# A change to a kernel

A Trainium2 kernel in raw Bass. Each change is traced through the code before it is run; then its result is given, and at the end why.

## The inputs

From the reference program:

~~~python
D_MODEL = 1024
BATCH = 1
SEQ = 256
DEPTH = 2
N_MIXERS = 2
N_GLA_LAYERS = (DEPTH + 1) // 2
N_ATTN_LAYERS = DEPTH // 2
GRID_W = 64
GLA_HEADS = 4
GLA_KEY_DIM = D_MODEL // 2
GLA_VAL_DIM = D_MODEL
GLA_DK = GLA_KEY_DIM // GLA_HEADS
GLA_DV = GLA_VAL_DIM // GLA_HEADS
GLA_GATE_RANK = 16
GLA_GATE_NORMALIZER = 16.0
GLA_CHUNK = 64
GLA_IN_DIM = 2 * GLA_KEY_DIM + 2 * GLA_VAL_DIM + 2 * GLA_GATE_RANK
ATTN_HEAD_DIM = 128
ATTN_Q_HEADS = D_MODEL // ATTN_HEAD_DIM
ATTN_KV_HEADS = 2
ATTN_GROUP = ATTN_Q_HEADS // ATTN_KV_HEADS
ATTN_QKV_DIM = (ATTN_Q_HEADS + 2 * ATTN_KV_HEADS) * ATTN_HEAD_DIM
QUERY_BLOCK = 128
ROPE_THETA = 10000.0
ROPE_PAIRS_PER_AXIS = ATTN_HEAD_DIM // 4
D_FF = 2816
CONV_WIDTH = 3
NORM_EPS = 1e-6
N_A = (DEPTH + 1) // 2
N_B = DEPTH // 2
WIDTH = 3 * D_MODEL // 2
LRU_HEADS = 12
LRU_BLOCK = WIDTH // LRU_HEADS
CONV_A = 4
CONV_B = 3
LRU_C = 8.0
_drawn_inputs = setup_inputs
def setup_inputs(seed=0):
    out = dict(first_inputs(seed))
    for name, value in second_inputs(seed + 1).items():
        if name != "x":
            out[name + "_2"] = value
    return out
def setup_inputs(seed=0):
    import zlib
    import numpy as np
    out = dict(_drawn_inputs(seed))
    spreads = {}
    factors = {'norm_mix': 3.498,
     'norm_ffn': 4.679,
     'gla_norm': 7.648,
     'attn_q_norm': 8.0,
     'attn_k_norm': 8.0,
     'ffn_b_conv': 4.774,
     'norm_g_2': 3.184,
     'a_conv_b_2': 9.587,
     'a_gate_b_2': 33.029,
     'final_g_2': 8.026}
    for name, (base, spread) in spreads.items():
        noise = np.random.default_rng([zlib.crc32(name.encode()), seed]).standard_normal(out[name].shape)
        drawn = base * np.exp(spread * noise) if base else spread * noise
        out[name] = __import__('jax').numpy.asarray(drawn.astype(out[name].dtype))
    for name, factor in factors.items():
        out[name] = (out[name] * factor).astype(out[name].dtype)
    return out
~~~

## The kernel

This version passes the check below. Parts that the changes do not touch are left out, as marked.

~~~python
import math
from contextlib import ExitStack
import numpy as np
import concourse.bass as bass
from concourse import mybir
P = 128
D = 1024
S = 256
T = S // P
KC = D // P
EPS = 1e-6
GLA_HEADS, GLA_DK, GLA_DV, GLA_RANK, CHUNK = 4, 128, 256, 16, 64
GLA_KEYS = GLA_HEADS * GLA_DK
# ... lines 14 to 24 left out
LRU_ITERS = LRU_HEADS // 2
# ... lines 26 to 32 left out
U_LRU = U_FFN[1] + FFN_UNITS
U_SC = U_LRU + 3 * LRU_ITERS
UNITS = U_SC + 3 * SC_ITERS
def sc_half(u):
    n = u - U_SC
# ... lines 38 to 42 left out
C_LCONV = C_GB + 2 * GLA_HEADS
# ... lines 44 to 49 left out
def generations():
    g, f, first, full = 0, 0, {}, {}
    stages = [("rank", 1, 1), ("q", 2, 0), ("k", 2, 0), ("z", 0, 4),
              ("att", 2 * GLA_HEADS, 2 * GLA_HEADS), ("o", 0, 2 * T), ("ffn0", 0, 0),
# ... lines 54 to 56 left out
        first[name], full[name] = g, f + 1
# ... lines 58 to 60 left out
def lru_plan():
# ... lines 62 to 67 left out
    assert u == U_SC
# ... lines 69 to 75 left out
def sc_unit(e, k):
    return up_unit(U_SC, e, k) - (e == SC_ITERS - 1)
# ... lines 78 to 96 left out
RANKS = COPIES * 2 * GLA_RANK
STEP_FFN = [0, FFN_ITERS]
STEP_LRU = 2 * FFN_ITERS
STEP_SC = STEP_LRU + LRU_ITERS + 1
SUM_FFN = [0, 2 * FFN_ITERS - 1]
SUM_SC = 2 * (2 * FFN_ITERS - 1)
RMS = {"mix0": 0, "gla": 2, "k": 4, "q": 5}
ROOTS = ["ffn0", "mix1", "ffn1", "lru", "sc", "final"]
SUMS = {"mix0": 0, "gla": 4, "ffn0": 6, "mix1": 10, "ffn1": 14, "lru": 18, "sc": 22, "final": 26}
class Chain:
    def __init__(self, eng, sem):
        self.eng, self.sem, self.n, self.per, self.i = eng, sem, 0, 0, 0
    def mark(self, ins):
        ins.then_inc(self.sem, 1)
        self.n += 1
    def wait(self):
        self.eng.wait_ge(self.sem, self.n + self.per * self.i)
    def enter(self, per, i):
        self.per, self.i, self.start = per, i, self.n
    def leave(self, trips):
        assert self.n - self.start == self.per, (self.n - self.start, self.per)
        self.n, self.per, self.i = self.start + self.per * trips, 0, 0
def two_block_kernel(nc, x_in, stream, par_in, row_in, wr_in, gup_in, gatew_in, rope_in, out):
    f32, f32r, u32 = mybir.dt.float32, mybir.dt.float32r, mybir.dt.uint32
    ALU, ACT, AX = mybir.AluOpType, mybir.ActivationFunctionType, mybir.AxisListType
    ctx = ExitStack()
    with ctx:
        def sem(name):
            return ctx.enter_context(nc.semaphore(name))
        top = (nc.sbuf_base + 63) // 64 * 64
        def put(name, shape, dt=f32, at=None):
            nonlocal top
            offset = top if at is None else at
            if at is None:
                top += (4 * int(np.prod(shape[1:])) + 63) // 64 * 64
            return nc.alloc_sbuf_tensor_at(name, shape, dt, offset=offset)
        raw = put("raw", [P, RAW, UNIT])
        w_hi = put("w_hi", [P, RING, UNIT], f32r)
        w_lo = put("w_lo", [P, RING, UNIT], f32r)
        x = put("x", [P, T, D])
        hh = put("hh", [P, KC, 2, S], f32r)
        h_hi, h_lo = hh[:, :, 0, :], hh[:, :, 1, :]
        par = put("par", [P, N_PAR])
        row = put("row", [P, N_ROW])
        wr = put("wr", [P, KC, 2 * GLA_RANK])
        gup = put("gup", [RANKS, 2, GLA_KEYS], f32r)
        rope = put("rope", [P, T, 2, HD])
        ident = put("ident", [P, P])
        causal = put("causal", [P, T, P])
        chunk_on = put("chunk_on", [P, S])
        power = put("power", [P, 20])
        rt = put("rt", [RANKS, S], f32r)
        half_mean = put("half_mean", [P, T])
        root = put("root", [P, (T + 1) * len(ROOTS)])
        stat, mean, rstd = (put(n, [P, 20]) for n in ("stat", "mean", "rstd"))
        sp4, sp8, lam_e, lam_s, lam_q, lam_p = (put(n, [P, LRU_HEADS]) for n in ("sp4", "sp8", "lam_e", "lam_s", "lam_q", "lam_p"))
        xn_at = top
        xn = put("xn", [P, T, D])
        a_hi = put("a_hi", [P, 2, 2, S], f32r)
        a_lo = put("a_lo", [P, 2, 2, S], f32r)
        stage_at = top
        gatew_at = nc.sbuf_usable_end // 64 * 64 - 4 * LRU_HEADS * 2 * P
        gatew = put("gatew", [P, LRU_HEADS, 2 * P], at=gatew_at)
        def stage(at, end, *buffers):
            made = []
            for name, shape in buffers:
                made.append(put(name, shape, at=at))
                at += (4 * int(np.prod(shape[1:])) + 31) // 32 * 32
            assert at <= end, (buffers[0][0], at - end)
            return made
        sbuf_end = nc.sbuf_usable_end
        v, qT, kT, la = stage(stage_at, sbuf_end, ("v", [P, T, D]), ("qT", [P, GLA_HEADS, S]),
                              ("kT", [P, GLA_HEADS, S]), ("la", [P, 2, GLA_HEADS, S]))
        wr_hi = put("wr_hi", [P, KC, RANKS], f32r, at=stage_at)
# ... lines 171 to 179 stand in the diff
        qT2, qr, kv, kr, kT2, nb, sm, mx, early = stage(
            stage_at, sbuf_end, ("qT2", [P, Q_HEADS, S]), ("qr", [P, T, D]), ("kv", [P, T, 2 * KV_HEADS * HD]),
            ("kr", [P, T, KV_HEADS * HD]), ("kT2", [P, KV_HEADS, S]),
            ("nb", [P, 2, 2]), ("sm", [P, 2, 2]), ("mx", [P, 2, 2]), ("early", [P, 1]))
        tabs, rtmp = stage(xn_at + 8 * D, stage_at, ("tabs", [P, 2, 2, T, HD]), ("rtmp", [P, D]))
        sq = put("sq", [P, D], at=xn_at)
        pt = put("pt", [P, 2, 2, S], at=xn_at)
        kn = put("kn", [P, T, KV_HEADS * HD], at=xn_at + 4 * D + 2 * D)
        pm = put("pm", [P, 2, 2, S], at=xn_at + 4 * D)
        xc, gg, rg, ig, ug, iu = stage(stage_at, gatew_at, *((n, [P, 2, S]) for n in ("xc", "gg", "rg", "ig", "ug", "iu")))
        xb, sgate, su, aa = stage(xn_at, xn_at + 4 * T * D, *((n, [P, 2, S]) for n in ("xb", "sgate", "su", "aa")))
        yy, actl = ig, iu
        pp, ct, sgs, ys, acts = stage(stage_at, gatew_at, *((n, [P, S]) for n in ("pp", "ct", "sgs", "ys", "acts")))
        ring = ctx.enter_context(nc.psum_tensor("ring", [P, 4, 512], f32))
        acc = ctx.enter_context(nc.psum_tensor("acc", [P, T, D], f32))
        x_loaded = [sem(f"x_loaded{t}") for t in range(T)]
        consts_loaded, gatew_loaded = sem("consts_loaded"), sem("gatew_loaded")
        rows_loaded = sem("rows_loaded")
        bank_done = sem("bank_done")
        half_added = sem("half_added")
        gup_loaded, gup_hi_ready, gup_ready = (sem(n) for n in ("gup_loaded", "gup_hi_ready", "gup_ready"))
        wr_hi_ready, wr_lo_ready = sem("wr_hi_ready"), sem("wr_lo_ready")
        raw_loaded = [sem(f"raw_loaded{s}") for s in range(RAW)]
        hi_split = sem("hi_split")
        lo_split = sem("lo_split")
        used = sem("used")
        filled = sem("filled")
        ring_free = sem("ring_free")
        acc_free = [sem(f"acc_free{t}") for t in range(T)]
        sumsq = sem("sumsq")
        head_sumsq = sem("head_sumsq")
        rms_ready = sem("rms_ready")
        half_ready, root_ready, inverse_ready = sem("half_ready"), sem("root_ready"), sem("inverse_ready")
        final_inverse, weighted = sem("final_inverse"), sem("weighted")
        xn_ready = sem("xn_ready")
        xn_front = sem("xn_front")
        x_turned = sem("x_turned")
        h_front = sem("h_front")
        h_hi_ready = sem("h_hi_ready")
        h_lo_ready = sem("h_lo_ready")
        heads_hi_ready = sem("heads_hi_ready")
        made = sem("made")
        tables_ready = sem("tables_ready")
        z_read = sem("z_read")
        z_abs, soft_ready, scan_ready = sem("z_abs"), sem("soft_ready"), sem("scan_ready")
        dd_ready, exps_ready, prod_ready = sem("dd_ready"), sem("exps_ready"), sem("prod_ready")
        v_ready, sg_ready = sem("v_ready"), sem("sg_ready")
        taps_ready = sem("taps_ready")
        gate_ready = sem("gate_ready")
        act_ready = sem("act_ready")
        a_hi_ready, a_lo_ready = sem("a_hi_ready"), sem("a_lo_ready")
        q_tile = sem("q_tile")
        q_read = sem("q_read")
        sq_ready, roped = sem("sq_ready"), sem("roped")
        k_turned, kT_taken, q_turned, qT_taken = (sem(n) for n in ("k_turned", "kT_taken", "q_turned", "qT_taken"))
        qT_front = sem("qT_front")
        nb_ready, exp_ready = sem("nb_ready"), sem("exp_ready")
        scores_ready = sem("scores_ready")
        probs_ready = sem("probs_ready")
        probs_turned = sem("probs_turned")
        pt_ready = sem("pt_ready")
        o_ready, o_free = sem("o_ready"), sem("o_free")
        lam_ready, sp4_ready = sem("lam_ready"), sem("sp4_ready")
        ri_ready, tanh_ready, decay_ready, sqrt_ready = (sem(n) for n in ("ri_ready", "tanh_ready", "decay_ready", "sqrt_ready"))
        cross_ready, summed = sem("cross_ready"), sem("summed")
        ffn_conv = sem("ffn_conv")
        pp_ready = sem("pp_ready")
        branch_free = sem("branch_free")
        conv_ready = sem("conv_ready")
        gate_free = sem("gate_free")
        branch_crossed, gate_crossed, gate_summed = sem("branch_crossed"), sem("gate_crossed"), sem("gate_summed")
        branch_used = sem("branch_used")
        out_ready, out_stored = [sem(f"out_ready{n}") for n in range(2 * T)], sem("out_stored")
        act_own, dve_own, pool_own = sem("act_own"), sem("dve_own"), sem("pool_own")
# ... lines 254 to 273 left out
        def _(sp):
# ... lines 275 to 304 left out
            loads(first, U_SC + 2)
            with sp.Fori(0, SC_ITERS - 3) as i:
                for k in range(RAW):
                    sp.wait_ge(lo_split, RAW * i + U_SC + 2 + k - RAW + 1)
                    load(U_SC + 2 + k, i, half=k == 2)
            for u in range(U_SC + 2 + RAW * (SC_ITERS - 3), UNITS):
                sp.wait_ge(lo_split, u - RAW + 1)
                load(u, half=sc_half(u))
            for t, half in ((0, 1), (0, 0), (1, 1), (1, 0)):
                at = slice(half * 512, (half + 1) * 512)
# ... lines 315 to 318 left out
        def _(pool):
# ... lines 320 to 326 left out
            own.mark(nc.gpsimd.memset(chunk_on[:, :], 1.0))
# ... lines 328 to 330 left out
            nc.gpsimd.affine_select(out=chunk_on[:, :].rearrange("p (c n) -> p c n", n=CHUNK),
                                    in_=chunk_on[:, :].rearrange("p (c n) -> p c n", n=CHUNK),
                                    compare_op=ALU.is_gt, fill=0.0, base=0,
                                    pattern=[[0, S // CHUNK], [1, CHUNK]], channel_multiplier=0).then_inc(made, 1)
            def rms(first, n, width, by=1.0):
                own.mark(nc.gpsimd.tensor_scalar(mean[:, first:first + n], stat[:, first:first + n],
                                                 by / width, by * EPS, ALU.mult, ALU.add))
# ... lines 338 to 340 left out
            def rms_of_x(name):
                for t in range(T):
                    pool.wait_ge(sumsq, SUMS[name] + 2 * t + 1)
                    part = nc.gpsimd.tensor_scalar(half_mean[:, t:t + 1], stat[:, 2 * t:2 * t + 1], EPS, None, ALU.add)
# ... lines 345 to 350 left out
                    own.mark(nc.gpsimd.tensor_tensor(mean[:, t:t + 1], stat[:, 2 * t + 1:2 * t + 2], half_mean[:, t:t + 1], ALU.add))
# ... lines 352 to 356 left out
            for t in range(T):
                pool.wait_ge(sumsq, SUMS["gla"] + t + 1)
                rms(GLA_HEADS * t, GLA_HEADS, GLA_DV)
# ... lines 360 to 383 left out
        def _(act):
            own = Chain(act, act_own)
            def split(u, i=0, half=False):
                n = UNIT // 2 if half else UNIT
                act.wait_ge(raw_loaded[u % RAW], 16 * (u // RAW + 1) + 16 * (RING // RAW) * i)
                if u >= RING:
                    act.wait_ge(used, u - RING + 1 + RING * i)
                nc.scalar.activation(w_hi[:, u % RING, 0:n], raw[:, u % RAW, 0:n], ACT.Copy).then_inc(hi_split, 1)
# ... lines 392 to 394 left out
            def sums(t, name, halves=(0, 1)):
                for half in halves:
                    if name != "mix0":
                        act.wait_ge(*((half_added, T * LAYERS.index(name) + t + 1), (acc_free[t], FREED[name]))[half])
                    at = slice(half * 512, (half + 1) * 512)
# ... lines 400 to 460 left out
            for d in range(2):
                for b in range(2):
                    act.wait_ge(filled, FULL["z"] + 2 * d + b)
                    for k in range(2):
                        h = 2 * b + k
                        c = C_GB + GLA_HEADS * d + h
                        last = nc.scalar.activation(lt[:, d, h, :], z_of(d, h), ACT.Abs, bias=par[:, c:c + 1])
# ... lines 468 to 471 left out
            for d in range(2):
                own.mark(nc.scalar.activation(lt[:, d, :, :], lt[:, d, :, :], ACT.Exp, scale=-1.0))
            own.wait()
            for d in range(2):
                nc.scalar.activation(lt[:, d, :, :], lt[:, d, :, :], ACT.Ln, bias=1.0).then_inc(soft_ready, 1)
            for u in range(5, 9):
                split(u)
            def exps(h):
# ... lines 480 to 482 left out
                nc.scalar.activation(ep[:, :, :], la[:, :, h, :], ACT.Exp, scale=1.0 / GATE_NORM).then_inc(exps_ready, 1)
                nc.scalar.activation(en[:, :, :], la[:, :, h, :], ACT.Exp, scale=-1.0 / GATE_NORM).then_inc(exps_ready, 1)
                nc.scalar.activation(ed[:, :, :], dd[:, :, :], ACT.Exp, scale=1.0 / GATE_NORM).then_inc(exps_ready, 1)
# ... lines 486 to 490 left out
            for h in range(1, GLA_HEADS):
# ... lines 492 to 498 left out
            for t in range(T):
                if t == 1:
                    split(16)
                for h in range(GLA_HEADS):
                    if h % 2 == 0:
                        act.wait_ge(filled, FULL["o"] + 2 * t + h // 2)
                    c = GLA_HEADS * t + h
                    last = nc.scalar.activation(xn[:, t, h * GLA_DV:(h + 1) * GLA_DV], o_of(t, h), ACT.Square, accum_out=stat[:, c:c + 1])
                    own.mark(last) if h < GLA_HEADS - 1 else last.then_inc(sumsq, 1)
# ... lines 508 to 565 left out
            def squares(t, half):
# ... lines 567 to 575 left out
                at = slice(half * 512, (half + 1) * 512)
# ... lines 577 to 675 left out
                own.wait()
                if e == 0:
                    act.wait_ge(sp4_ready, 1)
                for k in range(2):
                    h = 2 * e + k
                    nc.scalar.activation(ug[:, k, :], rg[:, k, :], ACT.Tanh, scale=sp4[:, h:h + 1]).then_inc(tanh_ready, 1)
            def lru_taps(j):
                if j:
                    act.wait_ge(branch_used, j)
                act.wait_ge(branch_free, j + 1)
                for k in range(2):
                    c = C_LCONV + 5 * (2 * j + k)
                    last = nc.scalar.activation(xc[:, k, :], xb[:, k, :], ACT.Identity,
                                                scale=par[:, c + 3:c + 4], bias=par[:, c + 4:c + 5])
                last.then_inc(taps_ready, 1)
            def decays(e):
                for k in range(2):
                    h = 2 * e + k
                    nc.scalar.activation(aa[:, k, :], rg[:, k, :], ACT.Exp, scale=sp8[:, h:h + 1]).then_inc(decay_ready, 1)
            def roots(e, parts=(slice(0, 2),)):
                act.wait_ge(tanh_ready, 2 * e + 2)
                for k in parts:
                    nc.scalar.activation(su[:, k, :], ug[:, k, :], ACT.Sqrt).then_inc(sqrt_ready, 1)
            def gated(j):
                act.wait_ge(used, LRU_UNIT["g", j] + 1)
                if j == 0:
                    nc.scalar.activation(gg[:, :, :], ring[:, 2:4, S:2 * S], ACT.Copy).then_inc(gate_crossed, 1)
                    act.wait_ge(gate_summed, 1)
                    gate = gg[:, :, :]
                else:
                    act.wait_ge(gate_free, j)
                    gate = ring[:, GATE_BANK, :].rearrange("p (k s) -> p k s", k=2)
                nc.scalar.activation(sgate[:, :, :], gate, ACT.Sigmoid).then_inc(gate_ready, 1)
            def act_high(e):
                act.wait_ge(act_ready, STEP_LRU + e + 1)
                act.wait_ge(used, LRU_UNIT["d", e - 2] + 1 if e >= 2 else U_LRU)
                nc.scalar.activation(a_hi[:, e % 2, :, :], actl[:, :, :], ACT.Copy).then_inc(a_hi_ready, 1)
            for j in range(LRU_ITERS):
                e, plan = j - 1, LRU_AHEAD[j]
                branch_taken(j)
                if j:
                    gates(e)
                    tanhs(e)
                lru_taps(j)
                if j:
                    decays(e)
                    roots(e)
                if j < 2:
                    gated(j)
                for u in plan[0]:
                    split(u)
                if j >= 2:
                    gated(j)
                for u in plan[1]:
                    split(u)
                if j == LRU_ITERS - 1:
                    last_gates(j)
                elif j:
                    act_high(e)
                for u in plan[2]:
                    split(u)
            e = LRU_ITERS - 1
            tanhs(e)
            decays(e)
            roots(e, (0, 1))
            for plan in LRU_AHEAD[LRU_ITERS]:
                for u in plan:
                    split(u)
            for k in range(2):
                act.wait_ge(act_ready, STEP_LRU + e + k + 1)
                if k == 0:
                    act.wait_ge(used, LRU_UNIT["d", e - 2] + 1)
                nc.scalar.activation(a_hi[:, e % 2, k, :], actl[:, k, :], ACT.Copy).then_inc(a_hi_ready, 1)
# ... lines 749 to 758 stand in the diff
                nc.scalar.activation(ct[:, :], pp[:, :], ACT.Identity, scale=par[:, bass.ds(c + 2, 1)], bias=0.0).then_inc(taps_ready, 1)
                if first:
                    split(U_SC + 5 + 3 * e, i, half=sc_half(U_SC + 5 + 3 * e))
                if splits:
                    crossed(sc_unit(e, 1) + 1 + 6 * i, 1)
                    act.wait_ge(summed, SUM_SC + 2 * e + 2 + 4 * i)
                    gate = usum[:, 1, 1, :]
                else:
                    act.wait_ge(used, sc_unit(e, 1) + 1)
                    gate = ring[:, 2, S:2 * S]
                nc.scalar.activation(sgs[:, :], gate, ACT.Silu).then_inc(gate_ready, 1)
                act.wait_ge(act_ready, STEP_SC + e + 1 + 2 * i)
                if splits:
                    act.wait_ge(used, U_SC + 3 * e - 1 + 6 * i)
                nc.scalar.activation(a_hi[:, e % 2, 0 if splits else 1, :], acts[:, :], ACT.Copy).then_inc(a_hi_ready, 1)
                for k in range(1, splits):
                    split(U_SC + 5 + 3 * e + k, i, half=sc_half(U_SC + 5 + 3 * e + k))
            sc_step(0, first=True)
            with act.Fori(0, (SC_ITERS - 6) // 2) as i:
                for e in (1, 2):
                    sc_step(e, i)
            for e in range(SC_ITERS - 5, SC_ITERS - 2):
                sc_step(e)
            sc_step(SC_ITERS - 2, splits=1)
            sc_step(SC_ITERS - 1, splits=0)
            root_table("final")
            def scaled(t, half):
                at = slice(half * 512, (half + 1) * 512)
                act.wait_ge(final_inverse, t + 1)
                act.wait_ge(weighted, T * t + 1)
                nc.scalar.activation(xn[:, t, at], xn[:, t, at], ACT.Copy, scale=rstd[:, t:t + 1]).then_inc(out_ready[2 * t + half], 1)
            sums(0, "final")
            rooted("final", 0)
            sums(1, "final", (0,))
            scaled(0, 0)
            sums(1, "final", (1,))
            rooted("final", 1)
            scaled(1, 0)
        @block.vector
        def _(dve):
            own = Chain(dve, dve_own)
            def split(u, i=0, half=False):
                n = UNIT // 2 if half else UNIT
                dve.wait_ge(hi_split, u + 1 + RING * i)
                nc.vector.tensor_tensor(w_lo[:, u % RING, 0:n], raw[:, u % RAW, 0:n], w_hi[:, u % RING, 0:n].bitcast(f32),
                                        ALU.subtract).then_inc(lo_split, 1)
            def split_half(u, half):
                at = slice(half * UNIT // 2, (half + 1) * UNIT // 2)
                dve.wait_ge(hi_split, u + 1)
                last = nc.vector.tensor_tensor(w_lo[:, u % RING, at], raw[:, u % RAW, at], w_hi[:, u % RING, at].bitcast(f32), ALU.subtract)
                own.mark(last) if half == 0 else last.then_inc(lo_split, 1)
            def inverted(name, t):
                n = T * ROOTS.index(name) + t
                dve.wait_ge(root_ready, n + 1)
                last = nc.vector.reciprocal(rstd[:, t:t + 1], root[:, n:n + 1])
                if (name, t) == ("sc", 0):
                    last.then_inc(inverse_ready, 1)
                    dve.wait_ge(inverse_ready, 1)
                elif name == "final":
                    last.then_inc(final_inverse, 1)
                    dve.wait_ge(final_inverse, t + 1)
                else:
                    own.mark(last)
                    own.wait()
            def normed(name, t, half):
                if name in ROOTS:
                    if half == 0:
                        inverted(name, t)
                else:
                    dve.wait_ge(rms_ready, RMS[name] + t + 1)
                at = slice(half * 512, (half + 1) * 512)
                nc.vector.tensor_scalar(xn[:, t, at], x[:, t, at], rstd[:, t:t + 1], None, ALU.mult).then_inc(xn_ready, 1)
            def front(name, t=0, b=0):
# ... lines 832 to 849 left out
            def low_of(name, t, b):
# ... lines 851 to 854 left out
                for kc in range(4 * b, 4 * b + 4):
                    c = C_GAMMA[name] + kc
                    part = slice(t * P, (t + 1) * P)
# ... lines 858 to 861 left out
            def residual(layer, units, t, halves=(0, 1)):
                for half in halves:
# ... lines 864 to 867 left out
                    at = slice(half * 512, (half + 1) * 512)
                    nc.vector.tensor_tensor(x[:, t, at], acc[:, t, at], x[:, t, at], ALU.add).then_inc(
# ... lines 870 to 898 left out
            def summing(units, k):
                dve.wait_ge(cross_ready, units)
                nc.vector.tensor_tensor(usum[:, k, :, :], ring[:, 2 * k:2 * k + 2, 0:S], usum[:, k, :, :],
                                        ALU.add).then_inc(summed, 1)
            def two(bank):
                return ring[:, bank % 4, :].rearrange("p (k s) -> p k s", k=2)
            for t in range(T):
                dve.wait_ge(x_loaded[t], 16)
                for half in range(2):
                    normed("mix0", t, half)
                if t == 0:
                    dve.wait_ge(consts_loaded, 16 * N_CONSTS)
                    front("mix0", 0)
            for b in range(2):
                front("mix0", 1, b)
            low("mix0")
            dve.wait_ge(wr_hi_ready, 1)
            nc.vector.tensor_tensor(copies(wr_lo), wr[:, :, :].unsqueeze(2).to_broadcast([P, KC, COPIES, 2 * GLA_RANK]),
                                    copies(wr_hi).bitcast(f32), ALU.subtract).then_inc(wr_lo_ready, 1)
            split(0)
            split(1)
            dve.wait_ge(filled, FULL["rank"])
            lower = slice(2 * GLA_RANK, 4 * GLA_RANK)
            own.mark(nc.vector.tensor_copy(rt[:, :], ring[0:RANKS, GEN["rank"] % 4, 0:S]))
            own.wait()
            nc.vector.tensor_tensor(rt[lower, :], ring[lower, GEN["rank"] % 4, 0:S], rt[lower, :].bitcast(f32),
                                    ALU.subtract).then_inc(ring_free, 1)
            dve.wait_ge(gup_hi_ready, 1)
            lower = slice(4 * GLA_RANK, RANKS)
            nc.vector.tensor_tensor(gup[lower, :, :], gup_raw[lower, :, :], gup[lower, :, :].bitcast(f32),
                                    ALU.subtract).then_inc(gup_ready, 1)
            def evicted(n):
                if n < 2:
                    dve.wait_ge(used, U_Q + n + 1)
                    nc.vector.tensor_scalar(qT[:, 2 * n:2 * n + 2, :], two(GEN["q"] + n), GLA_DK ** -0.5, None,
                                            ALU.mult).then_inc(ring_free, 1)
                else:
                    dve.wait_ge(used, U_Q + n + 1)
                    nc.vector.tensor_copy(kT[:, 2 * n - 4:2 * n - 2, :], two(GEN["q"] + n)).then_inc(ring_free, 1)
            split(2)
            evicted(0)
            split(3)
            evicted(1)
            for d in range(2):
                for b in range(2):
                    dve.wait_ge(z_abs, 2 * d + b + 1)
                    for k in range(2):
                        h = 2 * b + k
                        c = C_GB + GLA_HEADS * d + h
                        last = nc.vector.tensor_scalar(la[:, d, h, :], z_of(d, h), par[:, c:c + 1], 0.0, ALU.add, ALU.min)
                        own.mark(last) if k == 0 else last.then_inc(z_read, 1)
            evicted(2)
            split(4)
            dve.wait_ge(lam_ready, 1)
            own.mark(nc.vector.tensor_scalar(lam_q[:, :], lam_e[:, :], 2.0, None, ALU.add))
            own.wait()
            own.mark(nc.vector.reciprocal(lam_p[:, :], lam_q[:, :]))
            own.wait()
            own.mark(nc.vector.tensor_tensor(lam_s[:, :], lam_e[:, :], lam_p[:, :], ALU.mult))
            own.wait()
            own.mark(nc.vector.tensor_tensor(lam_q[:, :], lam_s[:, :], lam_s[:, :], ALU.mult))
            own.mark(nc.vector.memset(lam_p[:, :], 1.0 / 17))
            for n in (15, 13, 11, 9, 7, 5, 3, 1):
                own.wait()
                own.mark(nc.vector.tensor_tensor(lam_p[:, :], lam_p[:, :], lam_q[:, :], ALU.mult))
                own.wait()
                own.mark(nc.vector.tensor_scalar(lam_p[:, :], lam_p[:, :], 1.0 / n, None, ALU.add))
            own.wait()
            own.mark(nc.vector.tensor_tensor(lam_p[:, :], lam_p[:, :], lam_s[:, :], ALU.mult))
            own.mark(nc.vector.tensor_scalar(lam_q[:, :], par[:, C_LAM:C_LAM + LRU_HEADS], -1.0, 0.0, ALU.mult, ALU.max))
            own.wait()
            own.mark(nc.vector.scalar_tensor_tensor(out=lam_p[:, :], in0=lam_p[:, :], scalar=2.0, in1=lam_q[:, :],
                                                    op0=ALU.mult, op1=ALU.add))
            own.wait()
            own.mark(nc.vector.tensor_scalar(sp8[:, :], lam_p[:, :], -LRU_C, None, ALU.mult))
            nc.vector.tensor_scalar(sp4[:, :], lam_p[:, :], LRU_C / 2, None, ALU.mult).then_inc(sp4_ready, 1)
            split(5)
# ... lines 976 to 994 stand in the diff
                    end = by_chunk[:, :, CHUNK - 1:CHUNK] if d == 0 else by_chunk[:, :, 0:1]
                    last = nc.vector.tensor_tensor(dd[:, d, :].rearrange("p (c n) -> p c n", n=CHUNK),
                                                   end.to_broadcast([P, S // CHUNK, CHUNK]), by_chunk, ALU.subtract)
                    own.mark(last) if d == 0 else last.then_inc(dd_ready, 1)
            def products(h):
                dve.wait_ge(exps_ready, 3 * h + 3)
                for o, e, s in ((qd, ep, qT), (ki, en, kT), (kd, ed, kT)):
                    own.mark(nc.vector.tensor_tensor(o[:, :, :], e[:, :, :], s[:, h:h + 1, :].to_broadcast([P, 2, S]), ALU.mult))
                own.wait()
                C = CHUNK
                own.mark(nc.vector.tensor_scalar(kt[:, 0, 0:C], kd[:, 0, 0:C], ep[:, 0, 2 * C - 1:2 * C], None, ALU.mult))
                own.mark(nc.vector.tensor_copy(kt[:, 0, C:2 * C], kd[:, 0, C:2 * C]))
                own.mark(nc.vector.tensor_copy(qt[:, 0, 0:C], qd[:, 0, 2 * C:3 * C]))
                own.mark(nc.vector.tensor_scalar(qt[:, 0, C:2 * C], qd[:, 0, 3 * C:4 * C], ep[:, 0, 3 * C - 1:3 * C], None, ALU.mult))
                own.mark(nc.vector.tensor_copy(kt[:, 1, 0:C], kd[:, 1, 2 * C:3 * C]))
                own.mark(nc.vector.tensor_scalar(kt[:, 1, C:2 * C], kd[:, 1, 3 * C:4 * C], ep[:, 1, 2 * C:2 * C + 1], None, ALU.mult))
                own.mark(nc.vector.tensor_scalar(qt[:, 1, 0:C], qd[:, 1, 0:C], ep[:, 1, C:C + 1], None, ALU.mult))
                nc.vector.tensor_copy(qt[:, 1, C:2 * C], qd[:, 1, C:2 * C]).then_inc(prod_ready, 1)
            def scores(h):
                g = GEN["att"] + 2 * h
                near, far = (b[:, h, :].rearrange("p (t c) -> p t c", t=T) for b in (qT, kT))
                dve.wait_ge(filled, FULL["att"] + 2 * h)
                own.mark(nc.vector.tensor_copy(near, ring[:, g % 4, T * P:2 * T * P].rearrange("p (t c) -> p t c", t=T)))
                own.wait()
                nc.vector.copy_predicated(near, causal[:, :, :].bitcast(u32),
# ... lines 1020 to 1029 stand in the diff
                products(h)
                if h + 1 < GLA_HEADS:
                    differences(h + 1)
                split(9 + h)
            split(13)
            scores(GLA_HEADS - 1)
            for u in range(14, 16):
                split(u)
            for t in range(T):
                dve.wait_ge(rms_ready, RMS["gla"] + t + 1)
                for h in range(GLA_HEADS):
                    at = slice(h * GLA_DV, (h + 1) * GLA_DV)
                    c = GLA_HEADS * t + h
                    last = nc.vector.scalar_tensor_tensor(out=xn[:, t, at], in0=o_of(t, h), scalar=rstd[:, c:c + 1],
                                                          in1=sg[:, t, at], op0=ALU.mult, op1=ALU.mult)
                    if h % 2 == 1:
                        last.then_inc(xn_ready, 1)
                if t == 0:
                    front("turn")
                    low_of("turn", 0, 0)
            low_of("turn", 0, 1)
            split(16)
            for b in range(2):
                low_of("turn", 1, b)
            split(17)
            residual(1, U_GO + 4, 0)
            for half in range(2):
                normed("ffn0", 0, half)
            split(18)
            front("ffn0")
            for b in range(2):
                low_of("ffn0", 0, b)
            residual(1, U_GO + 4, 1)
            for half in range(2):
                normed("ffn0", 1, half)
            for b in range(2):
                low_of("ffn0", 1, b)
            split(19)
            def ffn(n):
                B, C, J, M = U_FFN[n], C_FFN[n], STEP_FFN[n], SUM_FFN[n]
                def conv(e, i, k, alone=False):
                    dve.wait_ge(taps_ready, 2 * J + 2 * e + k + 1 + 4 * i)
                    for tap, out_at, in_at in ((0, slice(1, S), slice(0, S - 1)), (2, slice(0, S - 1), slice(1, S))):
                        for half in range(2):
                            c = C + 8 * (2 * e + k) + 4 * half + tap + 32 * i
                            lo = half * S
                            at = ring[:, 2, lo + in_at.start:lo + in_at.stop] if alone else usum[:, k, half, in_at]
                            last = nc.vector.scalar_tensor_tensor(
                                out=cacc[:, k, half, out_at], in0=at,
                                scalar=par[:, bass.ds(c, 1)], in1=cacc[:, k, half, out_at], op0=ALU.mult, op1=ALU.add)
                            if (tap, half) != (2, 1):
                                own.mark(last)
                        if tap == 0:
                            own.wait()
                    last.then_inc(ffn_conv, 1)
                def step(e, i=0, first=False, last=False):
                    summing(M + 2 * e + 1 + 4 * i, 0)
                    if not first and not last:
                        split(B + 4 + 3 * e, i)
                    conv(e, i, 0)
                    if first:
                        split(B + 4 + 3 * e, i)
                        summing(M + 2 * e + 2 + 4 * i, 1)
                        conv(e, i, 1)
                        split(B + 5 + 3 * e, i)
                    elif last:
                        conv(e, i, 1, alone=True)
                    else:
                        summing(M + 2 * e + 2 + 4 * i, 1)
                        split(B + 5 + 3 * e, i)
                        conv(e, i, 1)
                        split(B + 6 + 3 * e, i)
                    dve.wait_ge(gate_ready, J + e + 1 + 2 * i)
                    own.wait()
# ... lines 1104 to 1130 left out
            def rotate(o, a, tmp, heads, n, t, freed=None):
# ... lines 1132 to 1145 left out
                return nc.vector.tensor_tensor(o, o, tmp, ALU.add)
# ... lines 1147 to 1151 left out
            nc.vector.tensor_reduce(out=stat[:, 16:16 + NK], in_=sq[:, 0:NK * HD].rearrange("p (g n) -> p g n", g=NK),
                                    axis=AX.X, op=ALU.add).then_inc(head_sumsq, 1)
# ... lines 1154 to 1175 left out
            def q_sums(t):
                dve.wait_ge(sq_ready, 2 * t + 3)
                nc.vector.tensor_reduce(out=stat[:, t * Q_HEADS:(t + 1) * Q_HEADS],
                                        in_=squared(t)[:, :].rearrange("p (g n) -> p g n", g=Q_HEADS), axis=AX.X,
                                        op=ALU.add).then_inc(head_sumsq, 1)
# ... lines 1181 to 1201 left out
            def heads_low(n):
                t, j = n // PAIRS, n % PAIRS
                part = slice(t * P, (t + 1) * P)
# ... lines 1205 to 1266 left out
            def lru_conv(j):
                if j == 0:
                    dve.wait_ge(branch_crossed, 1)
                    nc.vector.tensor_tensor(xb[:, :, :], ring[:, 0:2, 0:S], xb[:, :, :], ALU.add).then_inc(branch_free, 1)
                    dve.wait_ge(branch_free, 1)
                dve.wait_ge(taps_ready, 2 * STEP_LRU + j + 1)
                for back in (1, 2, 3):
                    for k in range(2):
                        c = C_LCONV + 5 * (2 * j + k) + 3 - back
                        last = nc.vector.scalar_tensor_tensor(
                            out=xc[:, k, back:S], in0=xb[:, k, 0:S - back], scalar=par[:, c:c + 1],
                            in1=xc[:, k, back:S], op0=ALU.mult, op1=ALU.add)
# ... lines 1279 to 1283 left out
            def scanned(e, k):
                own.mark(nc.vector.tensor_tensor_scan(out=yy[:, k, :], data0=aa[:, k, :], data1=iu[:, k, :], initial=0.0,
                                                      op0=ALU.mult, op1=ALU.add))
            def decayed(e):
                dve.wait_ge(branch_used, e + 1)
                dve.wait_ge(decay_ready, 2 * e + 2)
                own.mark(nc.vector.scalar_tensor_tensor(out=iu[:, :, :], in0=aa[:, :, :], scalar=1.0, in1=iu[:, :, :],
                                                        op0=ALU.add, op1=ALU.mult))
# ... lines 1292 to 1302 left out
            def lru_gate(j):
                if j == 0:
                    dve.wait_ge(gate_crossed, 1)
                    nc.vector.tensor_tensor(gg[:, :, :], ring[:, 2:4, 0:S], gg[:, :, :], ALU.add).then_inc(gate_summed, 1)
# ... lines 1307 to 1356 left out
            split_half(U_SC + 1, 0)
            late_boundary(5, U_SC, "sc")
            split_half(U_SC + 1, 1)
            for u in range(U_SC + 2, U_SC + 4):
                split(u)
            def sc_step(e, i=0, splits=3):
# ... lines 1363 to 1366 left out
                if splits:
                    split(U_SC + 4 + 3 * e, i, half=sc_half(U_SC + 4 + 3 * e))
                dve.wait_ge(taps_ready, 2 * STEP_LRU + LRU_ITERS + e + 1 + 2 * i)
                own.mark(nc.vector.scalar_tensor_tensor(out=ct[:, 1:S], in0=pp[:, 0:S - 1], scalar=par[:, bass.ds(c + 1, 1)],
                                                        in1=ct[:, 1:S], op0=ALU.mult, op1=ALU.add))
                own.wait()
                own.mark(nc.vector.scalar_tensor_tensor(out=ct[:, 2:S], in0=pp[:, 0:S - 2], scalar=par[:, bass.ds(c, 1)],
                                                        in1=ct[:, 2:S], op0=ALU.mult, op1=ALU.add))
# ... lines 1375 to 1386 left out
                if splits:
                    split(U_SC + 5 + 3 * e, i, half=sc_half(U_SC + 5 + 3 * e))
# ... lines 1389 to 1392 left out
                if splits == 3:
                    split(U_SC + 6 + 3 * e, i, half=sc_half(U_SC + 6 + 3 * e))
# ... lines 1395 to 1404 left out
            def weigh(t, half):
                at = slice(half * 512, (half + 1) * 512)
# ... lines 1407 to 1409 left out
            last_half = slice(512, D)
# ... lines 1411 to 1425 left out
        def _(pe):
# ... lines 1427 to 1608 left out
            for d in range(2):
                for h in range(GLA_HEADS):
# ... lines 1611 to 1618 left out
            def scores(h):
# ... lines 1620 to 1623 left out
                for t in range(T):
                    lo = t * P
                    nc.tensor.matmul(ring[:, g % 4, lo:lo + P], ki[:, 0, lo:lo + P], qd[:, 0, lo:lo + P],
                                     start=True, stop=True, skip_group_check=True)
                    nc.tensor.matmul(ring[0:C, g % 4, lo + C:lo + P], kd[:, 0, lo:lo + C], qd[:, 0, lo + C:lo + P],
                                     start=True, stop=True, skip_group_check=True)
                    up = T * P + lo
                    nc.tensor.matmul(ring[:, g % 4, up:up + P], ki[:, 1, lo:lo + P], qd[:, 1, lo:lo + P],
                                     start=True, stop=True, skip_group_check=True)
                    last = nc.tensor.matmul(ring[C:P, g % 4, up:up + C], kd[:, 1, lo + C:lo + P], qd[:, 1, lo:lo + C],
# ... lines 1634 to 1636 left out
                for d in range(2):
                    last = nc.tensor.matmul(ring[:, (g + 1) % 4, d * P:(d + 1) * P], kt[:, d, :], qt[:, d, :],
                                            start=True, stop=True, skip_group_check=True)
                last.then_inc(filled, 1)
            for h in range(GLA_HEADS):
# ... lines 1642 to 1644 left out
                tall(U_G + h, of_h, (2 * h, 2 * h + 1), first=h == 0, end=h == GLA_HEADS - 1)
            for t in range(T):
                for h in range(GLA_HEADS):
                    if (t, h) == (0, 0):
                        pe.wait_ge(ring_free, GEN["att"] + 2 * GLA_HEADS)
                    at = slice(h * GLA_DV, (h + 1) * GLA_DV)
# ... lines 1651 to 1700 left out
            for t in range(T):
                g = GEN["kv"] + t
                bank(g)
                for rank, parts in enumerate((((0, 0), (0, 1)), ((1, 0),))):
                    if (t, rank) == (0, 1):
                        turn("mix1", 1)
                    for kc in range(KC):
                        (has_high, has_low_of)[rank]("mix1", t, kc)
                        at = slice(kc % 4 * 512, (kc % 4 + 1) * 512)
# ... lines 1710 to 1896 left out
            first_pair("sc", U_SC, turn_at=(0, 4))
            sc_up(1)
            sc_down(0, U_SC + 4)
            with pe.Fori(0, (SC_ITERS - 4) // 2) as i:
                for e in (2, 3):
                    sc_up(e, i)
                    sc_down(e - 1, U_SC + 3 * e + 1, i)
# ... lines 1904 to 1922 left out
def weight_stream(w):
# ... lines 1924 to 1926 left out
    for first in (0, GLA_KEYS):
        for n in range(2):
            units.append(wide_unit(gla, list(range(first + 256 * n, first + 256 * (n + 1)))))
    for first in (2 * GLA_KEYS, 2 * GLA_KEYS + D):
# ... lines 1931 to 1952 left out
    units += [lru[u] for u in range(U_LRU, U_SC)]
# ... lines 1954 to 1962 left out
def channel_parameters(w):
    cols = [tiles(w["norm_mix"][0]), np.tile(tiles(w["gla_norm"][0]), (1, GLA_HEADS)), tiles(w["norm_ffn"][0]), tiles(w["norm_mix"][1]), tiles(w["norm_ffn"][1]),
# ... lines 1965 to 2012 left out
~~~

## The check

Each version is built for the chip and then run in the instruction-level simulator with its race detector on. The run must end, and the outputs must be finite and agree with the reference within bounds. A version can fail by a data race, a semaphore race, a deadlock, NaN or inf, wrong values, a read of memory that it has not written, or a refusal by the build. The simulator fills memory that was never written with NaN and refuses most reads of bytes that still belong to an earlier tile.

## Change 1, to the kernel above

~~~diff
--- before.py
+++ after.py
@@ -171,9 +171,9 @@
         wr_lo = put("wr_lo", [P, KC, RANKS], f32r, at=stage_at + 4 * KC * RANKS)
         gup_raw = put("gup_raw", [RANKS, 2, GLA_KEYS], at=stage_at + 4 * (T * D + 2 * GLA_HEADS * S))
         lt, = stage(xn_at, stage_at, ("lt", [P, 2, GLA_HEADS, S]))
-        ep, en, ed, dd, qd, ki, kd, qt, kt = stage(
-            xn_at, stage_at, *((n, [P, 2, S]) for n in ("ep", "en", "ed", "dd", "qd", "ki", "kd")),
-            ("qt", [P, 2, P]), ("kt", [P, 2, P]))
+        qd, ki, kd, qt, kt, ep, en, ed, dd = stage(
+            xn_at, stage_at, *((n, [P, 2, S]) for n in ("qd", "ki", "kd")), ("qt", [P, 2, P]), ("kt", [P, 2, P]),
+            *((n, [P, 2, S]) for n in ("ep", "en", "ed", "dd")))
         sg = put("sg", [P, T, D], at=xn_at + 4 * T * D)
         cacc, sgl, actf, usum = stage(stage_at, gatew_at, ("cacc", [P, 2, 2, S]), ("sgl", [P, 2, S]), ("actf", [P, 2, S]),
                                       ("usum", [P, 2, 2, S]))
@@ -749,10 +749,11 @@
             late_boundary("sc")
             for u in range(U_SC + 2, U_SC + 4):
                 split(u)
-            split(U_SC + 4, half=True)
             def sc_step(e, i=0, splits=3, first=False):
                 c = C_SCONV + 3 * e + 6 * i
                 crossed(sc_unit(e, 0) + 1 + 6 * i, 0)
+                if first:
+                    split(U_SC + 4, half=True)
                 if splits and not first:
                     split(U_SC + 5 + 3 * e, i, half=sc_half(U_SC + 5 + 3 * e))
                 act.wait_ge(pp_ready, e + 1 + 2 * i)
@@ -976,19 +977,15 @@
             evicted(3)
             split(6)
             dve.wait_ge(made, 3)
-            for d in range(2):
+            def scanned_gates(d, h):
+                order = slice(None) if d == 0 else slice(S - 1, None, -1)
+                own.mark(nc.vector.tensor_tensor_scan(out=la[:, d, h, order], data0=chunk_on[:, :], data1=lt[:, d, h, order],
+                                                      initial=0.0, op0=ALU.mult, op1=ALU.add))
+            def log_gates(d):
                 dve.wait_ge(soft_ready, d + 1)
                 own.wait()
                 dve.wait_ge(z_read, 4)
                 own.mark(nc.vector.tensor_tensor(lt[:, d, :, :], la[:, d, :, :], lt[:, d, :, :], ALU.subtract))
-                if d == 1:
-                    split(7)
-                own.wait()
-                for h in range(GLA_HEADS):
-                    order = slice(None) if d == 0 else slice(S - 1, None, -1)
-                    own.mark(nc.vector.tensor_tensor_scan(out=la[:, d, h, order], data0=chunk_on[:, :], data1=lt[:, d, h, order],
-                                                          initial=0.0, op0=ALU.mult, op1=ALU.add))
-            own.wait()
             def differences(h):
                 for d in range(2):
                     by_chunk = la[:, d, h, :].rearrange("p (c n) -> p c n", n=CHUNK)
@@ -1020,10 +1017,22 @@
                                           ring[:, g % 4, 0:T * P].rearrange("p (t c) -> p t c", t=T)).then_inc(ring_free, 1)
                 dve.wait_ge(filled, FULL["att"] + 2 * h + 1)
                 nc.vector.tensor_copy(far, ring[:, (g + 1) % 4, 0:T * P].rearrange("p (t c) -> p t c", t=T)).then_inc(ring_free, 1)
+            log_gates(0)
+            own.wait()
+            for h in range(GLA_HEADS):
+                scanned_gates(0, h)
+            log_gates(1)
+            split(7)
+            own.wait()
+            scanned_gates(1, 0)
+            own.wait()
             differences(0)
-            split(8)
+            for h in range(1, GLA_HEADS):
+                scanned_gates(1, h)
+            own.wait()
             products(0)
             differences(1)
+            split(8)
             split(9)
             for h in range(1, GLA_HEADS):
                 scores(h - 1)
~~~

### Trace

1. Hunks in order.
 - Stage layout: `qd, ki, kd, qt, kt` move to the front of the region at `xn_at`, and `ep, en, ed, dd` move behind them.
 - ScalarE: `split(U_SC + 4, half=True)` moves into `sc_step(0, first=True)`, after `crossed(..., 0)`. It touches `raw`, `w_hi`, `hi_split`.
 - VectorE: the scan loop becomes `scanned_gates` and `log_gates`, on `la`, `lt`, `chunk_on`, `dve_own`.
 - VectorE order: `differences(0)` now follows scan (1,0), scans (1,1..3) come after it, and `split(8)` goes behind `differences(1)`.

2. Layout in bytes from `xn_at`. A `[P, 2, S]` buffer is 2·256·4 = 2048 bytes and a `[P, 2, P]` one is 1024.
 - Before: ep 0, en 2048, ed 4096, dd 6144, qd 8192, ki 10240, kd 12288, qt 14336, kt 15360, end 16384.
 - After: qd 0, ki 2048, kd 4096, qt 6144, kt 7168, ep 8192, en 10240, ed 12288, dd 14336, end 16384.
 - `xn` is 8192 bytes and `a_hi` and `a_lo` are 4096 each, so `stage_at` is `xn_at` + 16384. The assertion `at <= end` holds with equality, as it did.

3. New overlaps. `lt` is 2·4·256·4 = 8192 bytes at 0, so it now lies under qd, ki, kd, qt, kt, and no longer under the ScalarE outputs. `sg` at 8192..16384 now lies over ep, en, ed, dd. `xn` lies over the products.

4. Can ScalarE's `exps(0)` damage `lt` while scans (1,1..3) still read it? It writes ep, en, ed at 8192..14336, and `lt` ends at 8192. VectorE's `dd` writes start at 14336. There is no shared byte, so these scans may run beside `exps(0)`.

5. Does `exps(0)` read a finished `la`? It reads `la[:, :, 0, :]`, both directions. Scans (0,0..3) and (1,0) are marked, and the `own.wait()` before `differences(0)` waits for all of them. The second difference carries `dd_ready`. The late scans write only `la[:, 1, 1..3, :]`, which is disjoint. For h = 1, `differences(1)` follows the `own.wait()` after the last scans, so `dd_ready` of 2 covers la for every head. The exact wait in `exps` is left out; the printed producer side remains sufficient for `dd_ready`.

6. VectorE dependences inside the scans. The Trainium skill's VectorE page warns that the drain does not make a same-engine read after write safe.
 - `log_gates(0)`, then `own.wait()`, then four scans reading `lt[:, 0]` and overwriting `la[:, 0]`.
 - `log_gates(1)`: `soft_ready` ≥ 2, `own.wait()`, `z_read` ≥ 4, then the subtraction into `lt[:, 1]`; `split(7)` carries no own mark; `own.wait()` precedes scan (1,0).
 - Scans (1,1..3) need the same subtraction, already waited for.
 All removed waits have a counterpart. `made` ≥ 3 still precedes everything that reads `chunk_on`. No Fori surrounds this code, so the Chain counts remain plain totals.

7. `products(0)` now writes over `lt`. Are the last scans finished reading? The `own.wait()` directly before `products(0)` waits for scans (1,1..3). ScalarE's Ln writes to `lt` were ordered by `soft_ready`. This is the access that the new layout makes dangerous, and that wait closes it.

8. `dd` reuse: `differences(1)` overwrites dd after `products(0)`, which waited `exps_ready` ≥ 3; the third increment is the Exp that reads dd. Later heads: `products(h)` waits 3h+3 before `differences(h+1)`. The order holds.

9. Product reuse: `scores(h - 1)` waits `filled` at FULL["att"]+2(h−1) and +1 before `products(h)` overwrites qd..kt. After the last head, ScalarE's Square writes `xn` over them behind `filled` ≥ FULL["o"]+..., later than every att increment. The Trainium skill's TensorE page states that MATMULs complete in program order, so PE's reads are over.

10. Could `sg` be written while ep or dd is still in use? The `sg` writer is left out. Its bytes previously belonged to qd, ki, kd, qt, kt, which PE reads in `scores(3)`, and each 2048-byte stretch holds some operand of it. An ordering behind those reads is also behind `prod_ready` of the last head, hence behind VectorE's reads of ep, en, ed and, through `exps_ready`, ScalarE's reads of dd. The old order carries the new one.

11. Earlier owners of 8192..16384: `a_hi` and `a_lo` get their first printed use in later stages, and `tabs` and `rtmp` also lie over `sg`, so their placement after it is unaffected.

12. Does the late `split(8)` close a cycle? The stream gives q and k units 0..3, v 4..7, g from 8.
 - VectorE reaches `split(8)` after `products(0)`, which needs `exps(0)`.
 - ScalarE runs `split(5)`..`split(8)` first. If RAW is 3, as the load loop's halves suggest, the raw load for unit 8 needs `lo_split` ≥ 6, i.e. split 5, which VectorE made before the scans.
 - Unit 7's low half still precedes `differences(0)`, so v can finish without unit 8.
 - Raw unit 11 would need `lo_split` ≥ 9, but ScalarE would have to demand it before `exps(0)`; lines 486 to 490 are left out, and nothing printed does so.
 - ScalarE's high half of unit 8 is already done, so `split(8)` and `split(9)` keep their numbering. `split(9)` keeps its place after `differences(1)`.
 No cycle appears in the printed lines.

13. ScalarE in the sc stage. `crossed(sc_unit(0, 0) + 1, 0)` concerns the first up unit. PE consumes units U_SC..U_SC+3 before `sc_down(0, U_SC + 4)`, so it needs no high half of U_SC+4 for this. VectorE's low halves through U_SC+3 come before its `sc_step`. The raw load of U_SC+4 waits `lo_split` ≥ U_SC+4−RAW+1, met by those. VectorE's `split(U_SC + 4)` waits `hi_split` ≥ U_SC+5, which ScalarE reaches next without waiting for that split. The high halves remain in unit order (U_SC+4 before U_SC+5), exactly one each, and Fori trips have `first` False. VectorE's `summing` call here is in left-out lines, but `crossed` coming earlier only supplies its increment sooner.

14. Forecast: the change should pass. The riskiest new access is `products(0)` writing qd, ki, kd over `lt` just after the delayed scans, closed by the `own.wait()` printed directly before it. Remaining doubt sits in the hidden `sg` writer and the hidden ScalarE splits around `exps(0)`.

Verdict before the run: it passes the check (chance of passing: 87 in 100).

### Result

The version passed the check. It also gave the right result on a Trainium2 chip.

## Why change 1 passed

A near version failed with a data race:

~~~text
RaceCondition: Single-core race (core 0)
READ(lt_86) without proper synchronization with prior op WRITE(dd_90) which is DVE instruction #73, but this READ is only synchronized with DVE instructions through #72.
Prior Instruction I-1929 : DVE TensorTensor wait:S[dve_own]>=37 out=[dt.float32@dd_90_set:[[512, 128], [1, 256]]] in=[dt.float32@la_82_set+63:[[2048, 128], [64, 4], [0, 64]], dt.float32@la_82_set:[[2048, 128], [1, 256]]] op=AluOpType.subtract  update:S[dve_own]++1
[cut]
~~~

From that version to this one:

~~~diff
--- before.py
+++ after.py
@@ -172,7 +172,7 @@
         gup_raw = put("gup_raw", [RANKS, 2, GLA_KEYS], at=stage_at + 4 * (T * D + 2 * GLA_HEADS * S))
         lt, = stage(xn_at, stage_at, ("lt", [P, 2, GLA_HEADS, S]))
-        ep, en, ed, dd, qd, ki, kd, qt, kt = stage(
-            xn_at, stage_at, *((n, [P, 2, S]) for n in ("ep", "en", "ed", "dd", "qd", "ki", "kd")),
-            ("qt", [P, 2, P]), ("kt", [P, 2, P]))
+        qd, ki, kd, qt, kt, ep, en, ed, dd = stage(
+            xn_at, stage_at, *((n, [P, 2, S]) for n in ("qd", "ki", "kd")), ("qt", [P, 2, P]), ("kt", [P, 2, P]),
+            *((n, [P, 2, S]) for n in ("ep", "en", "ed", "dd")))
         sg = put("sg", [P, T, D], at=xn_at + 4 * T * D)
         cacc, sgl, actf, usum = stage(stage_at, gatew_at, ("cacc", [P, 2, 2, S]), ("sgl", [P, 2, S]), ("actf", [P, 2, S]),
@@ -1030,4 +1030,5 @@
             for h in range(1, GLA_HEADS):
                 scanned_gates(1, h)
+            own.wait()
             products(0)
             differences(1)
~~~

The near version broke by the overlap of `lt` with `dd`, because `scanned_gates(1, h)` for h = 1 to 3 now runs after `differences(0)`.

In the near version's layout `dd` lay at 6144 to 8192 from `xn_at`, inside `lt` (0 to 8192). I-1929 writes `dd` for d = 0 at 6144 to 7168, which is `lt[:, 1, 2, :]`. The printed part of the message does not name the reading instruction; scan (1, 2) is the only printed later read of those bytes, synchronised only through #72 while the write is #73. With a wait there, the scan would only have read overwritten gates. In the kernel before the change all scans and an `own.wait()` stood ahead of `differences(0)`.

The new order `qd, ki, kd, qt, kt, ep, en, ed, dd` puts `dd` at 14336 and `ep` at 8192, so neither the differences nor `exps(0)` touches `lt`. The products now lie on it instead: `kd` at 4096 to 6144 covers `lt[:, 1, 0..1, :]`, the second of which scan (1, 1) reads. The `own.wait()` before `products(0)` closes that; dropping it under the new layout was not run.

The deciding rule, that a VectorE read overlapping an earlier VectorE write needs a wait or an explicit drain, comes from the message; the Trainium skill's VectorE page says it for a same-engine read after write.

The trace in hindsight. Steps 4 and 7 decided it: step 4 places the `dd` and ScalarE outputs at 8192 and above, beyond `lt`; step 7 names the `own.wait()` that orders the products after the late scans. Offsets, semaphore counts and the RAW = 3 inference recount correctly. Step 10 (the writer of `sg`), step 12 (unit numbering, ScalarE's lines around `exps(0)`) and step 13 (`crossed`, the order of PE's units) rested partly on left-out lines or inference. The pass settles these doubts for the simulator; separately, the chip run gave the right result.

To carry over. When part of a producer loop is moved behind a consumer, compare the byte ranges the moved instructions still read with everything written in between, and after a layout swap find the wait before the first write over those bytes.
